# A change to a kernel

A Trainium2 kernel in raw Bass. Each change is traced through the code before it is run; then its result is given, and at the end why.

## The inputs

From the reference program:

~~~python
D_MODEL = 1024
BATCH = 1
SEQ = 512
DEPTH = 2
GLA_HEADS = 4
GLA_DK = 64
GLA_DV = 128
GLA_RANK = 16
GLA_TAU = 16.0
GLA_CHUNK = 64
DIFF_HEADS = 4
DIFF_DH = 64
DIFF_DV = 2 * DIFF_DH
Q_BLOCK = 128
A_QK = GLA_HEADS * GLA_DK
A_V = GLA_HEADS * GLA_DV
B_QK = DIFF_HEADS * 2 * DIFF_DH
B_V = DIFF_HEADS * DIFF_DV
EVEN_IN = 2 * A_QK + 2 * A_V + GLA_RANK + 2 * B_QK + B_V
EVEN_MIX = A_V + B_V
DIL_PATTERNS = ((128, 1), (512, 4), (2048, 16))
DIL_GROUPS = 3
DIL_HEADS = 4
DIL_DH = 128
ODD_IN = DIL_GROUPS * 3 * DIL_HEADS * DIL_DH
ODD_MIX = DIL_HEADS * DIL_DH
D_FF = 2816
CONV_W = 3
EPS = 1e-6
N_EVEN = (DEPTH + 1) // 2
N_ODD = DEPTH // 2
GRID_W = 64
CTX_LEN = 256
HEAD_DIM = 64
ATTN_WIDTH = D_MODEL // 2
N_Q_HEADS = ATTN_WIDTH // HEAD_DIM
N_KV_HEADS = 2
Q_GROUP = N_Q_HEADS // N_KV_HEADS
KV_WIDTH = N_KV_HEADS * HEAD_DIM
ATTN_SCALE = HEAD_DIM ** -0.5
ROPE_THETA = 10000.0
POOL_WINDOWS = (2, 4, 8, 16)
POOL_WIDTH = D_MODEL - ATTN_WIDTH
CHUNK = 128
N_MOD = 9
def setup_inputs(seed=0):
    out = dict(first_inputs(seed))
    for name, value in second_inputs(seed + 1).items():
        if name != "x":
            out[name + "_2"] = value
    return out
def setup_inputs(seed=0):
    import zlib
    import numpy as np
    out = dict(_drawn_inputs(seed))
    spreads = {}
    factors = {'norm_ffn': 2.999,
     'ev_b_a': 2.961,
     'ev_gla_gain': 6.311,
     'ev_dq_gain': 4.566,
     'ev_dk_gain': 4.969,
     'ev_lq1': 6.184,
     'ev_lk1': 8.0,
     'ev_diff_gain': 4.793,
     'od_q_gain': 8.0,
     'od_k_gain': 8.0,
     'ffn_conv_b': 6.192,
     'ctx_2': 8.0,
     'c_ctx_2': 4.253,
     'b_mod_2': 5.589,
     'norm_g_2': 3.245,
     'qk_norm_g_2': 8.0,
     'pool_scale_2': 8.0,
     'v_norm_g_2': 21.575,
     'b_sp_2': 31.081,
     'ev_lq2': 8.0,
     'ev_lk2': 8.0}
    for name, (base, spread) in spreads.items():
        noise = np.random.default_rng([zlib.crc32(name.encode()), seed]).standard_normal(out[name].shape)
        drawn = base * np.exp(spread * noise) if base else spread * noise
        out[name] = __import__('jax').numpy.asarray(drawn.astype(out[name].dtype))
    for name, factor in factors.items():
        out[name] = (out[name] * factor).astype(out[name].dtype)
    return out
~~~

## The kernel

This version passes the check below. Parts that the changes do not touch are left out, as marked.

~~~python
from contextlib import ExitStack
import numpy as np
import concourse.bass as bass
from concourse import mybir
F32 = mybir.dt.float32
F32R = mybir.dt.float32r
U32 = mybir.dt.uint32
ALU = mybir.AluOpType
ACT = mybir.ActivationFunctionType
AX_X = mybir.AxisListType.X
P = 128
D = 1024
DC = D // P
S = 512
TT = S // P
CTX = 256
FF = 2816
FC = FF // P
SLAB = 2048
WPOOL = 512
GROUPS = [(0, 8), (8, 16), (16, FC)]
EPS = 1e-6
N_MOD = 9
DIL = (1, 4, 16)
POOL_WINDOWS = (2, 4, 8, 16)
PLAN = {}
_n = 0
for _name, _k in [("even_in", 13), ("even_out", 4), ("conv0", 34), ("odd_in0", 9), ("odd_in1", 9), ("odd_out", 4),
                  ("conv1", 34), ("ctx_ffn", 34), ("ctx_kv", 1), ("ffn00", 34), ("a_in", 5),
                  ("a_out", 4), ("ffn01", 34), ("ffn10", 34), ("c_in", 8), ("c_out", 4), ("ffn11", 34)]:
    PLAN[_name] = (_n, _k)
    _n += _k
NSLAB = _n
ROUND = {}
for _name, _k in [("even", 1), ("conv0", 3), ("odd", 1), ("conv1", 3), ("ctx_ffn", 3), ("ffn00", 3), ("a", 1),
                  ("ffn01", 3), ("ffn10", 3), ("c", 1), ("ffn11", 3)]:
    for _j in range(_k):
        ROUND[_name, _j] = len(ROUND)
NORM = {n: i for i, n in enumerate(["mix0", "cffn0", "mix1", "cffn1", "ctx0", "m00", "ctx1", "m01", "m02", "m10",
                                    "m11", "m12"])}
NORM_ROUND = {"ctx0": None, "ctx1": ("ctx_ffn", 2), "mix0": None, "cffn0": ("even", 0), "mix1": ("conv0", 2),
              "cffn1": ("odd", 0), "m00": ("conv1", 2), "m01": ("ffn00", 2), "m02": ("a", 0), "m10": ("ffn01", 2),
              "m11": ("ffn10", 2), "m12": ("c", 0)}
RSTD_SLOT = {n: 1 if n == "m00" else 0 for n in NORM}
TOKENS = {n: CTX if n in ("ctx0", "ctx1") else S for n in NORM}
SPLIT = {}
_n = 0
for _name, _k in [("mix0", 8), ("even", 8), ("cffn0", 8), ("conv0", FC), ("mix1", 8), ("odd", 4), ("cffn1", 8),
                  ("conv1", FC), ("ctx0", 8), ("ctx_ffn", FC), ("ctx1", 8), ("m00", 8), ("ffn00", FC), ("m01", 8),
                  ("a", 8), ("m02", 8), ("ffn01", FC), ("m10", 8), ("ffn10", FC), ("m11", 8), ("c", 8), ("m12", 8),
                  ("ffn11", FC)]:
    SPLIT[_name] = (_n, _k)
    _n += _k
PC = {}
_n = 0
for _name, _k in [("eps", 1), ("norm_mix", 16), ("norm_ffn", 16), ("conv_w", 2 * 3 * 2 * FC), ("conv_b", 2 * 2 * FC),
                  ("norm_g", 48), ("b_mod", 144), ("b_a", 2), ("gla_gain", 1), ("dq_gain", 1), ("dk_gain", 1),
                  ("diff_gain", 1), ("lam4", 4), ("odq", 1), ("odk", 1), ("qkn", 2), ("pool_scale", 4),
                  ("v_norm", 8)]:
    PC[_name] = _n
    _n += _k
NPAR = _n
KC_IDENT, KC_M1024, KC_M128, KC_M64, KC_CAUSAL, KC_ONES = 0, 128, 256, 384, 512, 640
NKEEP = 768
KE_GLA, KE_SCAN, NEVEN = 0, 128, 640
KO_NEAR, KO_G1, KO_G2, NODD = 0, 2048, 2176, 2304
KA_ROT, KA_COS, KA_SIN, KA_CNT, NA = 0, 128, 640, 1152, 1152 + 2048
NEG = -1e30
SM_MAX, SM_SUM = 8, 12
LN_EXP_SET = 6
LAMBDA_INIT = 0.2
SILU_CH = {n: FC * i for i, n in enumerate(["conv0", "conv1", "ctx_ffn", "ffn00", "ffn01", "ffn10", "ffn11"])}
CONV_CH = {"conv0": 0, "conv1": FC}
MOD = {"conv0": (0, 0, 1, 0), "conv1": (0, FC, 1, 2 * FC), "ffn00": (0, 2 * FC, 2, 4 * FC),
       "ffn01": (0, 4 * FC, 2, 6 * FC), "ffn10": (16, 6 * FC, 2, 8 * FC)}
NBLOCK = 2 * N_MOD * DC
def build(nc, stream, mod_stream, c_rows, params, xT, ctxT, keep, k_even, k_odd, k_a, w_a2, pool_w, w_spT, b_sp, out):
    def ts(i, n):
        return bass.ts(i, n)
    with ExitStack() as es:
        def sb(name, shape, dt=F32):
            return es.enter_context(nc.sbuf_tensor(name, shape, dt))
        def sem(name):
            return es.enter_context(nc.semaphore(name))
        x = sb("x", [P, DC, S])
        h_hi = sb("h_hi", [P, DC, S], F32R)
        h_lo = sb("h_lo", [P, DC, S], F32R)
        raw = sb("raw", [P, 2, SLAB])
        whi = sb("whi", [P, 2, SLAB], F32R)
        wlo = sb("wlo", [P, 2, SLAB], F32R)
        stg = sb("stg", [P, 2, S])
        sq = sb("sq", [P, 2, S])
        rstd = sb("rstd", [P, 2, S])
        par = sb("par", [P, NPAR])
        kp = sb("kp", [P, NKEEP])
        modT = sb("modT", [P, 144, 2])
        modA = sb("modA", [P, 8, 8])
        gates = sb("gates", [P, 7, 8])
        kctx = sb("kctx", [P, CTX])
        vctx = sb("vctx", [P, 2, P])
        ident_r = sb("ident_r", [P, P], F32R)
        causal_r = sb("causal_r", [P, P], F32R)
        small = sb("small", [P, 64])
        crow = sb("crow", [P, 2, D])
        mraw = sb("mraw", [P, 2, D])
        ident = kp[:, KC_IDENT:KC_IDENT + P]
        causal = kp[:, KC_CAUSAL:KC_CAUSAL + P]
        ones = kp[:, KC_ONES:KC_ONES + P]
        mean_of = {D: kp[:, KC_M1024:KC_M1024 + P], 128: kp[:, KC_M128:KC_M128 + P], 64: kp[:, KC_M64:KC_M64 + P]}
        def scope(tensors):
            made = []
            with ExitStack() as own:
                for name, shape, *dt in tensors:
                    made.append(own.enter_context(nc.sbuf_tensor(name, shape, dt[0] if dt else F32)))
            return made
        mid_hi, mid_lo, sg, cg, cv = scope([
            ("mid_hi", [P, 2, 8, S], F32R), ("mid_lo", [P, 2, 8, S], F32R), ("sg", [P, 2, S]),
            ("cg", [P, 2, S]), ("cv", [P, 2, S])])
        _, cx = scope([("below_cx", [P, 34 * S]), ("cx", [P, DC, CTX])])
        res = {S: x, CTX: cx}
        (aq, ak, sag, bq, bk, av, bv, arT, wa2, ke, gt, decay, attm, gb, kk, kkT, gst) = scope([
            ("aq", [P, 2, S]), ("ak", [P, 2, S]), ("sag", [P, 4, S]), ("bq", [P, 4, S]), ("bk", [P, 4, S]),
            ("av", [P, TT, S]), ("bv", [P, TT, S]), ("arT", [16, S]), ("wa2", [16, 256]), ("ke", [P, NEVEN]),
            ("gt", [P, 4, S]), ("decay", [P, 2, 8]), ("attm", [P, 2, S]), ("gb", [P, 2, S]), ("kk", [P, 2, S]),
            ("kkT", [P, 2, S]), ("gst", [P, 2, 7, P])])
        _, *dtmp = scope([("below", [P, 24 * S + S + 256 + NEVEN + 4 * S + 16 + 2 * S]),
                          ("dP", [P, 2, 2 * S]), ("dW", [P, 2, S]), ("dWT", [P, 2, S])])
        oq, okk, ov, ko, ko_r, oP, oW, oWT, oo = scope([
            ("oq", [P, 6, S]), ("okk", [P, 6, S]), ("ov", [P, 3, TT, 256]), ("ko", [P, NODD]), ("ko_r", [P, NODD], F32R),
            ("oP", [P, 2, 768]), ("oW", [P, 2, 768]), ("oWT", [P, 2, 768]), ("oo", [P, 4, S])])
        qa, kall, vall, pp, pa, pb, pd, ka, wpool, rot, aP, aW, aWT = scope([
            ("qa", [P, 4, S]), ("kall", [P, CTX + S]), ("vall", [P, 6, P]), ("pp", [P, 4, 16 + S]),
            ("pa", [P, 16 + S]), ("pb", [P, 16 + S]), ("pd", [P, 4, S]), ("ka", [P, NA]), ("wpool", [P, 4, P]),
            ("rot", [P, 2, S]), ("aP", [P, 2, 768]), ("aW", [P, 2, 768]), ("aWT", [P, 2, 768])])
        u, vt, wsp, bsp, sv, vss = scope([
            ("u", [P, 8, S]), ("vt", [P, TT, D]), ("wsp", [P, 8, P]), ("bsp", [P, 8, P]), ("sv", [P, 2, S]),
            ("vss", [P, 16])])
        pairs = [es.enter_context(nc.psum_tensor(f"banks{i}", [P, 2, 512], F32)) for i in range(4)]
        flat = [p_[:].rearrange("p b n -> p (b n)") for p_ in pairs]
        bank = [pairs[i // 2][:, i % 2, :] for i in range(8)]
        acc = [[bank[0], bank[1]], [bank[2], bank[3]]]
        aux = bank[4:8]
        raw_loaded = [sem("raw_loaded0"), sem("raw_loaded1")]
        whi_done = sem("whi_done")
        wlo_done = sem("wlo_done")
        wlo_pool_done = sem("wlo_pool_done")
        slab_done = sem("slab_done")
        stg_ready = sem("stg_ready")
        hi_done = sem("hi_done")
        lo_done = sem("lo_done")
        x_written = sem("x_written")
        x_loaded = sem("x_loaded")
        par_loaded = sem("par_loaded")
        stage_loaded = sem("stage_loaded")
        sq_ready = sem("sq_ready")
        stat_done = sem("stat_done")
        rstd_ready = sem("rstd_ready")
        dve_step = sem("dve_step")
        act_step = sem("act_step")
        pool_step = sem("pool_step")
        tap_done = sem("tap_done")
        center_done = sem("center_done")
        silu_done = sem("silu_done")
        ctx_loaded = sem("ctx_loaded")
        mod_loaded = [sem("mod_loaded0"), sem("mod_loaded1")]
        mod_col = sem("mod_col")
        crow_loaded = sem("crow_loaded")
        crow_ready = sem("crow_ready")
        small_ready = sem("small_ready")
        masks_ready = sem("masks_ready")
        stored = sem("stored")
        def att_sems(n):
            return {k: sem(f"{n}_{k}") for k in ("scores", "negmax", "probs", "weights", "turned", "copied", "mixed",
                                                 "taken")}
        def hn_sems(n):
            return {k: sem(f"{n}_{k}") for k in ("sq", "stat", "rstd", "out")}
        sem_diff, sem_odd, sem_a = att_sems("diff"), att_sems("odd"), att_sems("rope")
        hn = hn_sems("hn")
        HN = {}
        n = 0
        for name, k in [("qk", 8), ("gla", 4), ("diff", 4), ("odd0", 12), ("odd1", 12), ("a", 5), ("ctx", 1)]:
            HN[name] = (n, k)
            n += k
        gla = {k: sem(f"gla_{k}") for k in ("la", "abs", "b", "eb", "kk", "turned", "copied", "kv", "state", "att",
                                            "masked", "out", "taken", "lastdiff")}
        lam_sem = {k: sem(f"lam_{k}") for k in ("prod", "sum", "exp")}
        rope = {k: sem(f"rope_{k}") for k in ("rot", "done")}
        poolm = {k: sem(f"poolm_{k}") for k in ("diff", "mixed")}
        cmix = {k: sem(f"cmix_{k}") for k in ("ss", "rs", "v", "mixed", "sv")}
        DIFF_U = [(hd, t) for hd in range(4) for t in range(TT)]
        ODD_U = [(hh, r) for hh in range(2) for r in range(4)]
        A_U = [(hd, t) for hd in range(8) for t in range(TT)]
        def slab_of(name, i=0):
            return PLAN[name][0] + i
        def needs_round(e, norm, c):
            r = NORM_ROUND[norm]
            if r is None:
                e.wait_ge(ctx_loaded if norm == "ctx0" else x_loaded, 16)
            else:
                e.wait_ge(x_written, 8 * ROUND[r] + c + 1)
        def projections_taken(e, name):
            end = PLAN[name][0] + PLAN[name][1]
            e.wait_ge(whi_done, end + 2)
            e.wait_ge(wlo_done, end + 2)
        block = es.enter_context(nc.Block())
        @block.sync
        def _(sp):
            sp.dma_start(x[:], xT.rearrange("(c p) t -> p c t", p=P)).then_inc(x_loaded, 16)
            for s in range(2):
                sp.dma_start(raw[:, s, :], stream[s]).then_inc(raw_loaded[s], 16)
            def load(s, slot, at):
                sp.wait_ge(wlo_done, s - 1)
                sp.wait_ge(wlo_pool_done, s - 1)
                sp.dma_start(raw[:, slot, :], at).then_inc(raw_loaded[slot], 16)
            def loads(a, b):
                with sp.Fori(0, (b - a) // 2) as i:
                    for j in range(2):
                        load(a + j + 2 * i, (a + j) % 2,
                             stream[bass.ds(a + j + 2 * i, 1), :, :].rearrange("a p n -> (a p) n"))
                if (b - a) % 2:
                    load(b - 1, (b - 1) % 2, stream[b - 1])
            first = slab_of("conv1", 30)
            loads(2, first)
            sp.wait_ge(stg_ready, SPLIT["conv1"][0] + FC)
            sp.dma_start(cx[:], ctxT.rearrange("(c p) t -> p c t", p=P)).then_inc(ctx_loaded, 16)
            loads(first, NSLAB)
            sp.wait_ge(x_written, 8 * (ROUND["ffn11", 2] + 1))
            sp.dma_start(out.rearrange("(c p) t -> p c t", p=P), x[:]).then_inc(stored, 16)
            sp.wait_ge(stored, 16)
        @block.tensor
        def _(pe):
            mm = nc.tensor.matmul
            def slab_split(s):
                pe.wait_ge(whi_done, s + 1)
                pe.wait_ge(wlo_done, s + 1)
                pe.wait_ge(wlo_pool_done, s + 1)
            def w_tile(w, slot, kc, j, n=P):
                return w[:, slot, kc * 256 + j * P:kc * 256 + j * P + n]
            def slab_out(s, slot, a_hi, a_lo, K, T, js=(0, 1), split0=None):
                slab_split(s)
                for kc in range(K):
                    if split0 is not None:
                        pe.wait_ge(hi_done, split0 + kc + 1)
                        pe.wait_ge(lo_done, split0 + kc + 1)
                    for j in js:
                        o = acc[slot][j][:, 0:T]
                        hi, lo = w_tile(whi, slot, kc, j), w_tile(wlo, slot, kc, j)
                        mm(o, hi, a_hi[:, kc, 0:T], start=(kc == 0), stop=False)
                        mm(o, hi, a_lo[:, kc, 0:T], start=False, stop=False)
                        last = mm(o, lo, a_hi[:, kc, 0:T], start=False, stop=(kc == K - 1))
                last.then_inc(slab_done, 1)
            def slab_tokens(s, slot, tiles, col0=0, ncol=256):
                slab_split(s)
                for i, tok in enumerate(tiles):
                    o = acc[slot][i // 2][:, 256 * (i % 2):256 * (i % 2) + ncol]
                    for kc in range(DC):
                        w_h = whi[:, slot, kc * 256 + col0:kc * 256 + col0 + ncol]
                        w_l = wlo[:, slot, kc * 256 + col0:kc * 256 + col0 + ncol]
                        a_h, a_l = h_hi[:, kc, tok], h_lo[:, kc, tok]
                        mm(o, a_h, w_h, start=(kc == 0), stop=False)
                        mm(o, a_l, w_h, start=False, stop=False)
                        last = mm(o, a_h, w_l, start=False, stop=(kc == DC - 1))
                last.then_inc(slab_done, 1)
            def slabs(s0, n, a_hi, a_lo, K, T, split0=None):
                peel = min(2, n) if split0 is not None else 0
                for i in range(peel):
                    slab_out(s0 + i, (s0 + i) % 2, a_hi, a_lo, K, T, split0=split0 if i == 0 else None)
                if (n - peel) // 2 > 1:
                    with pe.Fori(0, (n - peel) // 2) as i:
                        for j in range(2):
                            s = s0 + peel + j
                            slab_out(s + 2 * i, s % 2, a_hi, a_lo, K, T)
                    rest = s0 + peel + (n - peel) // 2 * 2
                else:
                    rest = s0 + peel
                for s in range(rest, s0 + n):
                    slab_out(s, s % 2, a_hi, a_lo, K, T)
            def stat(norm, c, T):
                n = 8 * NORM[norm] + c
                pe.wait_ge(sq_ready, n + 1)
                mm(aux[0][:, 0:T], mean_of[D], sq[:, n % 2, 0:T], start=(c == 0), stop=(c == 7)).then_inc(stat_done, 1)
            def slabs_and_stats(s0, a_hi, a_lo, K, T, norm, split0=None):
                for i in range(4):
                    slab_out(s0 + i, (s0 + i) % 2, a_hi, a_lo, K, T, split0=split0 if i == 0 else None)
                    if norm and i == 1 and NORM[norm]:
                        pe.wait_ge(rstd_ready, NORM[norm])
                    if norm and i >= 1:
                        stat(norm, 2 * i - 2, TOKENS[norm])
                        stat(norm, 2 * i - 1, TOKENS[norm])
                if norm:
                    stat(norm, 6, TOKENS[norm])
                    stat(norm, 7, TOKENS[norm])
            def ffn(name, split_h, T, norm, early=None):
                s, n0 = slab_of(name), SPLIT[name][0]
                slabs(s, 8, h_hi, h_lo, DC, T, split0=SPLIT[split_h][0])
                slabs(s + 8, 8, h_hi, h_lo, DC, T)
                slabs(s + 16, 4, mid_hi[:, 0], mid_lo[:, 0], 8, T, split0=n0)
                slabs(s + 20, 6, h_hi, h_lo, DC, T)
                slabs(s + 26, 4, mid_hi[:, 1], mid_lo[:, 1], 8, T, split0=n0 + 8)
                if early:
                    for c in range(8):
                        stat(early, c, TOKENS[early])
                slabs_and_stats(s + 30, mid_hi[:, 0], mid_lo[:, 0], 6, T, norm, split0=n0 + 16)
            def head_stats(name, tiles, width, T=S):
                for i in tiles:
                    n = HN[name][0] + i
                    pe.wait_ge(hn["sq"], n + 1)
                    mm(aux[n % 2][:, 0:T], mean_of[width], sq[:, n % 2, 0:T], start=True, stop=True)\
                        .then_inc(hn["stat"], 1)
            def attention(sems, n0, end, scores, nblocks, w_ap, mix):
                def score(n):
                    if n >= n0 + 2:
                        pe.wait_ge(sems["probs"], n - 1)
                    scores(n, acc[n % 2]).then_inc(sems["scores"], 1)
                def turn(n):
                    pe.wait_ge(sems["weights"], n + 1)
                    if n >= 1:
                        pe.wait_ge(sems["copied"], n)
                    for b in range(nblocks(n)):
                        last = nc.tensor.transpose(aux[b // 4][:, (b % 4) * P:(b % 4) * P + P],
                                                   w_ap[:, n % 2, b * P:(b + 1) * P], ident)
                    last.then_inc(sems["turned"], 1)
                def mixed(n):
                    pe.wait_ge(sems["copied"], n + 1)
                    mix(n).then_inc(sems["mixed"], 1)
# ... lines 326 to 334 left out
            def masked(dst, lhsT, rhs, col, mask):
                mm(dst, lhsT, rhs, start=True, stop=False)
                w = mask.shape[1]
                return mm(dst[:, col:col + w], ident_r[:], mask, start=False, stop=True)
# ... lines 339 to 341 left out
            s = slab_of("even_in")
            slab_out(s, s % 2, h_hi, h_lo, DC, S, js=(0,), split0=SPLIT["mix0"][0])
            slabs(s + 1, 5, h_hi, h_lo, DC, S)
            for i in range(6, 9):
                slab_out(s + i, (s + i) % 2, h_hi, h_lo, DC, S)
                head_stats("qk", [2 * i - 12, 2 * i - 11], 64)
            toks = [slice(t * P, (t + 1) * P) for t in range(TT)]
# ... lines 349 to 374 left out
            def gla_att(hd):
                p, b = hd // 2, 64 * (hd % 2)
                if hd >= 2:
                    pe.wait_ge(gla["masked"], hd - 1)
                for t in range(TT):
                    tk = slice(t * P, (t + 1) * P)
                    last = mm(aux[hd % 2][:, tk], ak[b:b + 64, p, tk], aq[b:b + 64, p, tk], start=True, stop=True)
                last.then_inc(gla["att"], 1)
# ... lines 383 to 406 left out
            def diff_scores(n, dst):
                hd, t = DIFF_U[n]
                for c in range(2):
                    last = masked(dst[c][:, 0:(t + 1) * P], bq[64 * c:64 * c + 64, hd, t * P:(t + 1) * P],
                                  bk[64 * c:64 * c + 64, hd, 0:(t + 1) * P], t * P, causal_r[:])
                return last
            def diff_mix(n):
                hd, t = DIFF_U[n]
                if t == 0 and hd >= 2:
                    pe.wait_ge(sem_diff["taken"], hd - 1)
                for b in range(t + 1):
                    last = mm(aux[2 + hd % 2][:, t * P:(t + 1) * P], bv[:, b, hd * P:(hd + 1) * P],
                              dtmp[2][:, n % 2, b * P:(b + 1) * P], start=(b == 0), stop=(b == t))
                return last
            pe.wait_ge(masks_ready, 2)
            attention(sem_diff, 0, 16, diff_scores, lambda n: DIFF_U[n][1] + 1, dtmp[1], diff_mix)
            head_stats("diff", range(4), 128)
            slabs_and_stats(slab_of("even_out"), h_hi, h_lo, DC, S, "cffn0", split0=SPLIT["even"][0])
            ffn("conv0", "cffn0", S, "mix1")
            for ps in range(2):
                s = slab_of(f"odd_in{ps}")
                for i in range(6):
                    slab_out(s + i, (s + i) % 2, h_hi, h_lo, DC, S, split0=SPLIT["mix1"][0] if ps + i == 0 else None)
                    if i:
                        head_stats(f"odd{ps}", [2 * i - 2, 2 * i - 1], 128)
# ... lines 432 to 438 left out
                def odd_scores(n, dst):
                    hh, r = ODD_U[n % 8]
                    masked(dst[0], oq[:, hh, r:S:4], okk[:, hh, :], 0, ko_r[:, KO_NEAR + r * S:KO_NEAR + (r + 1) * S])
                    for g, k in ((1, KO_G1), (2, KO_G2)):
                        last = masked(dst[1][:, (g - 1) * P:g * P], oq[:, 2 * g + hh, r:S:4],
                                      okk[:, 2 * g + hh, r:S:4], 0, ko_r[:, k:k + P])
                    return last
                def odd_mix(n):
                    hh, r = ODD_U[n % 8]
                    if r == 0 and n // 4 >= 2:
                        pe.wait_ge(sem_odd["taken"], n // 4 - 1)
                    o = aux[2 + hh % 2][:, r * P:(r + 1) * P]
                    for b in range(6):
                        v = ov[:, 0, b, hh * P:(hh + 1) * P] if b < 4 else ov[:, b - 3, r, hh * P:(hh + 1) * P]
                        last = mm(o, v, oWT[:, n % 2, b * P:(b + 1) * P], start=(b == 0), stop=(b == 5))
                    return last
# ... lines 455 to 457 left out
            ffn("conv1", "cffn1", S, "m00", early="ctx0")
            ffn("ctx_ffn", "ctx0", CTX, "ctx1")
            s = slab_of("ctx_kv")
            split0 = SPLIT["ctx1"][0]
            slab_split(s)
            slot = s % 2
            for kc in range(DC):
                pe.wait_ge(hi_done, split0 + kc + 1)
                pe.wait_ge(lo_done, split0 + kc + 1)
                o = acc[slot][0][:, 0:CTX]
                mm(o, w_tile(whi, slot, kc, 0), h_hi[:, kc, 0:CTX], start=(kc == 0), stop=False)
                mm(o, w_tile(whi, slot, kc, 0), h_lo[:, kc, 0:CTX], start=False, stop=False)
                mm(o, w_tile(wlo, slot, kc, 0), h_hi[:, kc, 0:CTX], start=False, stop=(kc == 7))
            for i in range(2):
                o = acc[slot][1][:, P * i:P * i + P]
                for kc in range(DC):
                    a_h, a_l = h_hi[:, kc, i * P:(i + 1) * P], h_lo[:, kc, i * P:(i + 1) * P]
                    mm(o, a_h, w_tile(whi, slot, kc, 1), start=(kc == 0), stop=False)
# ... lines 476 to 479 left out
            s = slab_of("a_in")
            slab_out(s, s % 2, h_hi, h_lo, DC, S, split0=SPLIT["m01"][0])
            slab_out(s + 1, (s + 1) % 2, h_hi, h_lo, DC, S)
            head_stats("a", [0, 1], 64)
            slot = (s + 2) % 2
            slab_split(s + 2)
            for kc in range(DC):
                o = acc[slot][0][:]
                mm(o, w_tile(whi, slot, kc, 0), h_hi[:, kc, :], start=(kc == 0), stop=False)
                mm(o, w_tile(whi, slot, kc, 0), h_lo[:, kc, :], start=False, stop=False)
                mm(o, w_tile(wlo, slot, kc, 0), h_hi[:, kc, :], start=False, stop=(kc == 7))
            for i in range(4):
                o = acc[slot][1][:, P * i:P * i + P]
                for kc in range(DC):
                    a_h, a_l = h_hi[:, kc, i * P:(i + 1) * P], h_lo[:, kc, i * P:(i + 1) * P]
                    mm(o, a_h, w_tile(whi, slot, kc, 1), start=(kc == 0), stop=False)
# ... lines 496 to 499 left out
            def rotate(i):
                pe.wait_ge(hn["out"], HN["a"][0] + i + 1)
                if i >= 2:
                    pe.wait_ge(rope["done"], i - 1)
                src = qa[:, i, :] if i < 4 else kall[:, CTX:]
                mm(aux[2 + i % 2][:], ka[:, KA_ROT:KA_ROT + P], src, start=True, stop=True).then_inc(rope["rot"], 1)
            head_stats("a", [2, 3], 64)
            rotate(0)
            rotate(1)
            slab_out(s + 3, (s + 3) % 2, h_hi, h_lo, DC, S)
            head_stats("a", [4], 64)
            rotate(2)
            rotate(3)
            slab_out(s + 4, (s + 4) % 2, h_hi, h_lo, DC, S)
            head_stats("ctx", [0], 64, CTX)
            rotate(4)
            projections_taken(pe, "a_in")
            pe.wait_ge(rope["done"], 5)
            pe.wait_ge(hn["out"], HN["ctx"][0] + 1)
            def a_scores(n, dst):
                hd, t = A_U[n]
                b = 64 * (hd // 4)
                q = qa[b:b + 64, hd % 4, t * P:(t + 1) * P]
                mm(dst[0][:], q, kall[b:b + 64, 0:512], start=True, stop=True)
                return mm(dst[1][:, 0:256], q, kall[b:b + 64, 512:768], start=True, stop=True)
            def a_mix(n):
                hd, t = A_U[n]
                b = 64 * (hd // 4)
                if t == 0 and hd >= 2:
                    pe.wait_ge(sem_a["taken"], hd - 1)
                for k in range(6):
                    last = mm(aux[2 + hd % 2][b:b + 64, t * P:(t + 1) * P], vall[:, k, b:b + 64],
                              aWT[:, n % 2, k * P:(k + 1) * P], start=(k == 0), stop=(k == 5))
                return last
# ... lines 534 to 538 left out
            pe.wait_ge(stg_ready, SPLIT["a"][0] + 8)
            slabs_and_stats(slab_of("a_out"), h_hi, h_lo, DC, S, "m02", split0=SPLIT["a"][0])
            ffn("ffn01", "m02", S, "m10")
            ffn("ffn10", "m10", S, "m11")
            s = slab_of("c_in")
            slab_out(s, s % 2, h_hi, h_lo, DC, S, split0=SPLIT["m11"][0])
            for i in range(1, 4):
                slab_out(s + i, (s + i) % 2, h_hi, h_lo, DC, S)
            for i in range(4):
                slab_tokens(s + 4 + i, (s + 4 + i) % 2, toks)
            pe.wait_ge(cmix["v"], TT)
            pe.wait_ge(stage_loaded, 112)
            for g in range(8):
# ... lines 552 to 556 left out
                last.then_inc(cmix["mixed"], 1)
            slabs_and_stats(slab_of("c_out"), h_hi, h_lo, DC, S, "m12", split0=SPLIT["c"][0])
            ffn("ffn11", "m12", S, None)
        @block.scalar
        def _(act):
            step = [0]
            def link(ins):
                step[0] += 1
                ins.then_inc(act_step, 1)
                act.wait_ge(act_step, step[0])
            A = nc.scalar.activation
            def split_next(s, i2=0):
                if s + 2 < NSLAB:
                    act.wait_ge(raw_loaded[s % 2], 16 * ((s + 2) // 2 + 1) + 8 * i2)
                    act.wait_ge(slab_done, s + 1 + i2)
                    A(whi[:, s % 2, :], raw[:, s % 2, :], ACT.Copy).then_inc(whi_done, 1)
            def square(norm, c, T):
                needs_round(act, norm, c)
                n = 8 * NORM[norm] + c
                if n >= 2:
                    act.wait_ge(stat_done, n - 1)
                A(sq[:, n % 2, 0:T], res[T][:, c, :], ACT.Square).then_inc(sq_ready, 1)
            def load_ln_exp():
                act.add_instruction(mybir.InstLoadActFuncSet(act_func_set_id=LN_EXP_SET,
                                                             name=nc.get_next_instruction_name(),
                                                             engine=mybir.EngineType.Activation))
            def inv_rms(src, tmp, dst):
                link(A(tmp, src, ACT.Ln, bias=par[:, PC["eps"]:PC["eps"] + 1]))
                return A(dst, tmp, ACT.Exp, scale=-0.5)
            def norm(name, T):
                inverse(name, T)
                normed_hi(name, T)
            def normed_hi(name, T):
                for c in range(8):
                    split_hi(SPLIT[name][0] + c, h_hi[:, c, 0:T], T)
            def inverse(name, T):
                k = NORM[name]
                load_ln_exp()
                act.wait_ge(stat_done, 8 * k + 8)
                if hn_count[0]:
                    act.wait_ge(hn["out"], hn_count[0])
                r = rstd[:, RSTD_SLOT[name], 0:T]
                inv_rms(aux[0][:, 0:T], r, r).then_inc(rstd_ready, 1)
            hn_count = [0]
            def split_hi(n, dst, T=S):
                act.wait_ge(stg_ready, n + 1)
                A(dst, stg[:, n % 2, 0:T], ACT.Copy).then_inc(hi_done, 1)
            def head_square(n, src, T=S):
                if n >= 2:
                    act.wait_ge(hn["stat"], n - 1)
                A(sq[:, n % 2, 0:T], src, ACT.Square).then_inc(hn["sq"], 1)
            def head_inverse(n, T=S):
                act.wait_ge(hn["stat"], n + 1)
                if n >= 2:
                    act.wait_ge(hn["out"], n - 1)
                r = rstd[:, n % 2, 0:T]
                inv_rms(aux[n % 2][:, 0:T], r, r).then_inc(hn["rstd"], 1)
            def head_step(name, i, s, srcs):
                n = HN[name][0] + i
                for k in range(n - 2, n):
                    if k >= HN[name][0]:
                        head_inverse(k)
                act.wait_ge(whi_done, s + 3)
                for j, src in enumerate(srcs):
                    if j:
                        act.wait_ge(wlo_done, s + 3)
                    head_square(n + j, src)
                hn_count[0] = n + len(srcs)
            def head_norm(name, srcs, ready):
                n0 = HN[name][0]
                cnt = len(srcs)
                for i in range(cnt + 1):
                    if i < cnt:
                        ready(i)
                        head_square(n0 + i, srcs[i])
                    if i:
                        head_inverse(n0 + i - 1)
                hn_count[0] = n0 + cnt
            def mod_load(m, used, i2, per):
                act.wait_ge(mod_col, used + 2 * i2)
                if isinstance(i2, int):
                    src = mod_stream[m]
                else:
                    src = mod_stream[bass.ds(m + per * i2, 1), :, :].rearrange("a p n -> (a p) n")
                act.dma_start(mraw[:, m % 2], src).then_inc(mod_loaded[m % 2], 16)
            def ffn(name, kind, T, layer, norm_name, early=None):
                s0, n0 = slab_of(name), SPLIT[name][0]
                def chunk(s, slot, c, i2, n, dst):
# ... lines 645 to 651 left out
                    if kind == "conv":
                        wc = PC["conv_w"] + layer * 3 * 2 * FC
                        bc = PC["conv_b"] + layer * 2 * FC
                        act.wait_ge(stg_ready, n - 1 + i2)
                        A(cg[:, b, 0:T], g, ACT.Identity, scale=par[:, bass.ds(wc + 2 * 2 * FC + c + i2, 1)],
                          bias=par[:, bass.ds(bc + c + i2, 1)]).then_inc(center_done, 1)
                        A(cv[:, b, 0:T], v, ACT.Identity, scale=par[:, bass.ds(wc + 2 * 2 * FC + FC + c + i2, 1)],
                          bias=par[:, bass.ds(bc + FC + c + i2, 1)]).then_inc(center_done, 1)
                    else:
                        act.wait_ge(stg_ready, n - 1 + i2)
                        A(sg[:, b, 0:T], g, ACT.Silu).then_inc(silu_done, 1)
                    split_next(s, i2)
                    if mods:
                        mod_load(m + 1, q, i2, per)
                    if kind == "conv":
                        act.wait_ge(tap_done, 4 * (CONV_CH[name] + c) + 2 + 4 * i2)
                        A(sg[:, b, 0:T], cg[:, b, 0:T], ACT.Silu).then_inc(silu_done, 1)
                    act.wait_ge(stg_ready, n + 1 + i2)
                    A(dst, stg[:, b, 0:T], ACT.Copy).then_inc(hi_done, 1)
                    if mods and per == 2 and m + 2 < NBLOCK:
                        mod_load(m + 2, q + 1, i2, per)
                def up(s, c0, cnt, slot_mid):
                    assert (n0 + c0) % 2 == 0
                    tail = 2 if name in MOD and MOD[name][1] + MOD[name][2] * (c0 + cnt - MOD[name][0]) == NBLOCK else 0
                    for j in range(2):
                        chunk(s + j, (s + j) % 2, c0 + j, 0, n0 + c0 + j, mid_hi[:, slot_mid, j, 0:T])
                    with act.Fori(0, (cnt - tail) // 2 - 1) as i:
                        for j in range(2):
                            chunk(s + 2 + j, (s + j) % 2, c0 + 2 + j, 2 * i, n0 + c0 + 2 + j,
                                  mid_hi[:, slot_mid, bass.ds(2 * i + 2 + j, 1), 0:T])
                    for j in range(cnt - tail, cnt):
                        chunk(s + j, (s + j) % 2, c0 + j, 0, n0 + c0 + j, mid_hi[:, slot_mid, j, 0:T])
                up(s0, 0, 8, 0)
                up(s0 + 8, 8, 8, 1)
# ... lines 686 to 695 left out
            def last_round(s0, norm_name, T):
                for i in range(4):
                    split_next(s0 + i)
                    if norm_name:
                        square(norm_name, 2 * i, TOKENS[norm_name])
                        square(norm_name, 2 * i + 1, TOKENS[norm_name])
            def attention(sems, n0, end, width, ncomp, scale, p_ap, wt_ap):
                def expo(n):
                    act.wait_ge(sems["negmax"], n + 1)
                    if n >= n0 + 2:
                        act.wait_ge(sems["weights"], n - 1)
                    b = n % 2
                    for c in range(ncomp):
                        w = width(n)
                        last = A(p_ap[:, b, c * S:c * S + w], flat[b][:, c * S:c * S + w], ACT.Exp, scale=scale,
                                 bias=small[:, SM_MAX + 2 * b + c:SM_MAX + 2 * b + c + 1],
                                 accum_out=small[:, SM_SUM + 4 * b + c:SM_SUM + 4 * b + c + 1])
                    last.then_inc(sems["probs"], 1)
                def copy(n):
                    act.wait_ge(sems["turned"], n + 1)
                    if n >= 2:
                        act.wait_ge(sems["mixed"], n - 1)
                    w = width(n)
                    A(wt_ap[:, n % 2, 0:w], flat[2][:, 0:w], ACT.Copy).then_inc(sems["copied"], 1)
# ... lines 720 to 724 left out
            def take(name, i, dst, w=S):
                s = slab_of(name, i)
                act.wait_ge(slab_done, s + 1)
                if dst is not None:
                    A(dst, acc[s % 2][0][0:dst.shape[0], 0:w], ACT.Copy)
                split_next(s)
# ... lines 731 to 826 left out
            inverse("m00", S)
            ffn("ctx_ffn", "swiglu", CTX, 0, "ctx1")
            norm("ctx1", CTX)
            take("ctx_kv", 0, kctx[:], w=CTX)
            normed_hi("m00", S)
            ffn("ffn00", "swiglu", S, 0, "m01")
# ... lines 833 to 836 left out
            for i in range(2):
                take("a_in", i, qa[:, 2 * i, :])
                head_step("a", 2 * i, slab_of("a_in", i), [qa[:, 2 * i, :], qa[:, 2 * i + 1, :]])
            take("a_in", 2, kall[:, CTX:])
            head_step("a", 4, slab_of("a_in", 2), [kall[:, CTX:]])
            take("a_in", 3, pp[:, 0, 8:8 + S])
            head_inverse(HN["a"][0] + 4)
            head_square(HN["ctx"][0], kctx[:], CTX)
            take("a_in", 4, pp[:, 2, 8:8 + S])
            head_inverse(HN["ctx"][0], CTX)
            hn_count[0] += 1
            projections_taken(act, "a_in")
# ... lines 849 to 890 left out
        def _(dve):
            V = nc.vector
            step = [0]
            def link(ins):
                step[0] += 1
                ins.then_inc(dve_step, 1)
                dve.wait_ge(dve_step, step[0])
            WD = SLAB - WPOOL
            def split_next(s, i2=0):
                if s + 2 < NSLAB:
                    dve.wait_ge(whi_done, s + 3 + i2)
                    dve.wait_ge(slab_done, s + 1 + i2)
                    V.tensor_tensor(wlo[:, s % 2, 0:WD], raw[:, s % 2, 0:WD], whi[:, s % 2, 0:WD].bitcast(F32),
                                    ALU.subtract).then_inc(wlo_done, 1)
            def stg_free(n):
                if n >= 2:
                    dve.wait_ge(hi_done, n - 1)
                    dve.wait_ge(lo_done, n - 1)
# ... lines 909 to 938 left out
            def mod_column(name, q, i2=0):
                cm, m0, per, q0 = MOD[name]
                m, w = (m0 + (q - q0) // 2, q % 2) if per == 1 else (m0 + q - q0, 0)
                dve.wait_ge(mod_loaded[m % 2], 16 * (m // 2 + 1) + 8 * per * i2)
                if q:
                    dve.wait_ge(mod_col, q + 2 * i2)
                V.scalar_tensor_tensor(out=flat[3], in0=mraw[:, m % 2], scalar=1.0, in1=crow[:, w], op0=ALU.mult,
                                       op1=ALU.mult, accum_out=modT[:, bass.ds(m + per * i2, 1), w])\
                    .then_inc(mod_col, 1)
            def mod_bias(name):
                cm, m0, per, q0 = MOD[name]
                n = per * (FC - cm)
                dve.wait_ge(mod_col, q0 + 2 * (FC - cm))
                b0 = PC["b_mod"] + m0
                for w in range(2 if per == 1 else 1):
                    link(V.tensor_tensor(modT[:, m0:m0 + n, w], modT[:, m0:m0 + n, w], par[:, b0:b0 + n], ALU.add))
            adapted = [0]
            def adapt(norms, halves):
                for n, ly, j, w in norms:
                    k = 72 * ly + 8 * (3 * j + 1)
                    g = par[:, PC["norm_g"] + 24 * ly + 8 * j:PC["norm_g"] + 24 * ly + 8 * j + 8]
                    V.scalar_tensor_tensor(out=modA[:, n, :], in0=modT[:, k:k + 8, w], scalar=1.0, in1=g, op0=ALU.add,
                                           op1=ALU.mult).then_inc(small_ready, 1)
                for n, ly, j, w in halves:
                    k = 72 * ly + 8 * (3 * j + 2)
                    V.tensor_scalar(gates[:, n, :], modT[:, k:k + 8, w], 1.0 if j == 1 else 0.5, None, ALU.mult)\
                        .then_inc(small_ready, 1)
                adapted[0] += len(norms) + len(halves)
                dve.wait_ge(small_ready, 1 + adapted[0])
            def ffn(name, kind, T, layer, gate, early=None):
                s0, n0 = slab_of(name), SPLIT[name][0]
                def chunk(s, slot, c, i2, n):
                    b = n % 2
                    g, v = acc[slot][0], acc[slot][1]
                    if kind == "conv":
                        wc = PC["conv_w"] + layer * 3 * 2 * FC
                        k0 = CONV_CH[name] + c
                        for h, (buf, ps) in enumerate(((cg, g), (cv, v))):
                            dve.wait_ge(center_done, 2 * k0 + h + 1 + 2 * i2)
                            for tap, sh in ((1, 1), (0, 2)):
# ... lines 979 to 985 left out
                        dve.wait_ge(tap_done, 4 * k0 + 4 + 4 * i2)
                        right = cv[:, b, 0:T]
                    else:
                        right = v[:, 0:T]
                    dve.wait_ge(silu_done, SILU_CH[name] + c + 1 + i2)
                    dve.wait_ge(hi_done, n - 1 + i2)
                    dve.wait_ge(lo_done, n - 1 + i2)
                    V.tensor_tensor(stg[:, b, 0:T], sg[:, b, 0:T], right, ALU.mult).then_inc(stg_ready, 1)
                    if kind != "conv":
                        split_next(s, i2)
# ... lines 996 to 999 left out
                def up(s, c0, cnt):
                    for j in range(2):
                        chunk(s + j, (s + j) % 2, c0 + j, 0, n0 + c0 + j)
                    with dve.Fori(0, cnt // 2 - 1) as i:
                        for j in range(2):
                            chunk(s + 2 + j, (s + j) % 2, c0 + 2 + j, 2 * i, n0 + c0 + 2 + j)
                def round_(s, r, a=0, b=4):
                    for i in range(a, b):
                        residual((s, i), r, T, gate)
# ... lines 1009 to 1019 left out
            def head_out(name, i, src, gain, dst, T=S):
                n = HN[name][0] + i
                dve.wait_ge(hn["rstd"], n + 1)
                V.scalar_tensor_tensor(out=dst, in0=src, scalar=gain, in1=rstd[:, n % 2, 0:T], op0=ALU.mult,
                                       op1=ALU.mult).then_inc(hn["out"], 1)
            def head_norm(name, srcs, gain):
                for i, src in enumerate(srcs):
                    head_out(name, i, src, gain, src)
# ... lines 1028 to 1070 left out
            def take(name, i, dst, w=S):
                s = slab_of(name, i)
                dve.wait_ge(slab_done, s + 1)
                if dst is not None:
                    V.tensor_copy(dst, acc[s % 2][1][:, 0:w])
                split_next(s)
# ... lines 1077 to 1095 left out
            def qk_out(i):
                t_ = (bq, bk)[i // 4][:, i % 4, :]
                g = PC["dq_gain"] if i < 4 else PC["dk_gain"]
                head_out("qk", i, t_, par[:, g:g + 1], t_)
# ... lines 1100 to 1177 left out
            def diff_after(n):
                hd, t = DIFF_U[n]
                if t == TT - 1:
                    dve.wait_ge(sem_diff["mixed"], n + 1)
                    V.tensor_copy(bq[:, hd, :], aux[2 + hd % 2][:]).then_inc(sem_diff["taken"], 1)
            attention(sem_diff, 0, 16, 2, 0.125, dtmp[0], dtmp[1], lambda n: DIFF_U[n][1] + 1, diff_after)
            dve.wait_ge(sem_diff["taken"], 4)
            def free(i):
                stg_free(n0 + 4 + i)
# ... lines 1187 to 1202 left out
                def odd_out(i):
                    qk, j, g = (oq, okk)[i % 2], 2 * (i // 2), (PC["odq"], PC["odk"])[i % 2]
                    for k in range(2):
                        head_out(f"odd{ps}", 2 * i + k, qk[:, j + k, :], par[:, g:g + 1], qk[:, j + k, :])
# ... lines 1207 to 1221 left out
                def odd_after(n):
                    hh, r = ODD_U[n % 8]
                    if r == 3:
                        dve.wait_ge(sem_odd["mixed"], n + 1)
                        V.tensor_copy(oo[:, n // 4, :].rearrange("p (n r) -> p r n", r=4),
                                      aux[2 + hh][:].rearrange("p (r n) -> p r n", r=4)).then_inc(sem_odd["taken"], 1)
# ... lines 1228 to 1236 left out
            def before_last_round():
                adapt([(0, 0, 0, 1), (1, 0, 1, 1), (2, 0, 0, 0), (3, 0, 1, 0)],
                      [(0, 0, 0, 1), (1, 0, 0, 0)])
                norm("ctx0", CTX, lambda c: modA[:, 0, c:c + 1], (0, 1))
            ffn("conv1", "conv", S, 1, None, early=before_last_round)
            ffn("ctx_ffn", "swiglu", CTX, 0, 0)
            norm("ctx1", CTX, lambda c: modA[:, 1, c:c + 1], (24, 1))
            norm("m00", S, lambda c: modA[:, 2, c:c + 1], (0, 0), chunks=range(2))
            take("ctx_kv", 0, vctx[:].rearrange("p t n -> p (t n)"), w=CTX)
            qn = PC["qkn"]
            norm("m00", S, lambda c: modA[:, 2, c:c + 1], (0, 0), chunks=range(2, 8))
# ... lines 1248 to 1254 left out
            def a_out(i):
                t_ = qa[:, i, :] if i < 4 else kall[:, CTX:]
                g = qn if i < 4 else qn + 1
                head_out("a", i, t_, par[:, g:g + 1], t_)
            def rotary(i):
                t_ = qa[:, i, :] if i < 4 else kall[:, CTX:]
                dve.wait_ge(rope["rot"], i + 1)
                if i:
                    dve.wait_ge(rope["done"], i)
                link(V.tensor_tensor(rot[:, 0, :], aux[2 + i % 2][:], ka[:, KA_SIN:KA_SIN + S], ALU.mult))
                link(V.tensor_tensor(rot[:, 1, :], t_, ka[:, KA_COS:KA_COS + S], ALU.mult))
                V.tensor_tensor(t_, rot[:, 0, :], rot[:, 1, :], ALU.add).then_inc(rope["done"], 1)
# ... lines 1267 to 1281 left out
            rotary(4)
            head_out("ctx", 0, kctx[:], par[:, qn + 1:qn + 2], kall[:, 0:CTX], CTX)
            projections_taken(dve, "a_in")
            def a_after(n):
                hd, t = A_U[n]
                if t == TT - 1:
                    b = 64 * (hd // 4)
                    dve.wait_ge(sem_a["mixed"], n + 1)
                    V.tensor_copy(qa[b:b + 64, hd % 4, :], aux[2 + hd % 2][b:b + 64, :]).then_inc(sem_a["taken"], 1)
# ... lines 1291 to 1336 left out
        def _(pool):
            G = nc.gpsimd
            WD = SLAB - WPOOL
            step = [0]
            def link(ins):
                step[0] += 1
                ins.then_inc(pool_step, 1)
                pool.wait_ge(pool_step, step[0])
            def split_w(slot, whi_at, done_at):
                pool.wait_ge(whi_done, whi_at)
                if done_at is not None:
                    pool.wait_ge(slab_done, done_at)
                G.tensor_tensor(wlo[:, slot, WD:], raw[:, slot, WD:], whi[:, slot, WD:].bitcast(F32), ALU.subtract)\
                    .then_inc(wlo_pool_done, 1)
            def splits(s0, n):
                loop = max(0, min(n, NSLAB - 2 - s0)) // 2
                if loop > 1:
                    with pool.Fori(0, loop) as i:
                        for j in range(2):
                            split_w((s0 + j) % 2, s0 + j + 3 + 2 * i, s0 + j + 1 + 2 * i)
                else:
                    loop = 0
                for s in range(s0 + 2 * loop, s0 + n):
                    if s + 2 < NSLAB:
                        split_w(s % 2, s + 3, s + 1)
            def split_h(name, T=S, first=0, count=8):
                for c in range(first, first + count):
                    n = SPLIT[name][0] + c
                    pool.wait_ge(hi_done, n + 1)
                    G.tensor_tensor(h_lo[:, c, 0:T], stg[:, n % 2, 0:T], h_hi[:, c, 0:T].bitcast(F32), ALU.subtract)\
                        .then_inc(lo_done, 1)
            def ffn(name, T, early=None):
                s0, n0 = slab_of(name), SPLIT[name][0]
                def up(s, c0, cnt, slot_mid):
                    with pool.Fori(0, cnt // 2) as i:
                        for j in range(2):
                            split_w((s + j) % 2, s + j + 3 + 2 * i, s + j + 1 + 2 * i)
                            pool.wait_ge(hi_done, n0 + c0 + j + 1 + 2 * i)
                            G.tensor_tensor(mid_lo[:, slot_mid, bass.ds(2 * i + j, 1), 0:T],
                                            stg[:, (n0 + c0 + j) % 2, 0:T].unsqueeze(1),
                                            mid_hi[:, slot_mid, bass.ds(2 * i + j, 1), 0:T].bitcast(F32),
                                            ALU.subtract).then_inc(lo_done, 1)
                up(s0, 0, 8, 0)
# ... lines 1380 to 1400 left out
            ffn("conv1", S, early="ctx0")
            ffn("ctx_ffn", CTX)
            split_h("ctx1", CTX)
            splits(slab_of("ctx_kv"), 1)
            split_h("m00", S)
# ... lines 1406 to 1410 left out
            W = 16 + S
# ... lines 1412 to 1434 left out
def columns(a):
    a = np.asarray(a, np.float32).reshape(-1)
    if a.size < P:
        a = np.concatenate([a, np.zeros(P - a.size, np.float32)])
    return a.reshape(-1, P).T
def slab(w, cols):
    part = np.concatenate([w[:, a:b] for a, b in cols], axis=1)
    out = np.zeros((8 * P, 256), np.float32)
    out[:part.shape[0], :part.shape[1]] = part
    return out.reshape(8, P, 256).transpose(1, 0, 2).reshape(P, SLAB)
def ffn_slabs(up, down):
    def ups(a, b):
        return [slab(up, [(c * P, c * P + P), (FF + c * P, FF + c * P + P)]) for c in range(a, b)]
    def downs(a, b):
        return [slab(down[a * P:b * P], [(256 * i, 256 * i + 256)]) for i in range(4)]
    (a0, b0), (a1, b1), (a2, b2) = GROUPS
    return ups(a0, b0) + ups(a1, b1) + downs(a0, b0) + ups(a2, b2) + downs(a1, b1) + downs(a2, b2)
def wide(w, at, n):
    return [slab(w, [(at + 256 * i, at + 256 * i + 256)]) for i in range(n)]
# ... lines 1454 to 1483 left out
def modulation_stream(w_mod):
    w = np.asarray(w_mod).reshape(2, D, N_MOD * DC, P).transpose(0, 2, 3, 1)
    return np.ascontiguousarray(w).reshape(NBLOCK, P, D)
def parameter_table(i):
    g = {k: np.asarray(v) for k, v in i.items()}
    def both(a):
        return np.concatenate([a.reshape(-1), a.reshape(-1)])
# ... lines 1491 to 1542 left out
def kernel(**inputs):
# ... lines 1544 to 1562 left out
    aps = {n: nc.dram_tensor(n, a.shape, mybir.dt.from_np(a.dtype), kind="ExternalInput").ap()
           for n, a in arrays.items()}
    out = nc.dram_tensor("out", (D, S), F32, kind="ExternalOutput").ap()
# ... lines 1566 to 1569 left out
~~~

## The check

Each version is built for the chip and then run in the instruction-level simulator with its race detector on. The run must end, and the outputs must be finite and agree with the reference within bounds. A version can fail by a data race, a semaphore race, a deadlock, NaN or inf, wrong values, a read of memory that it has not written, or a refusal by the build. The simulator fills memory that was never written with NaN and refuses most reads of bytes that still belong to an earlier tile. The race detector takes semaphore waits and drains, with what follows from them, as order. Queue order serves between TensorE's matmuls and transposes, except in the row-tile case below; on another engine it does not order a compute instruction's write after an earlier compute instruction's read, whatever the distance. It also counts as data races, when nothing orders them, two engines on one PSUM bank and 32-partition quadrant, reads included; two matmuls from different row tiles of one tiling mode into one bank and quadrant; and two Pool instructions in which different Q7 cores both read or both write the same 16 partitions, the cores being counted from each operand's start partition. A wait on an engine's compute instruction covers its earlier compute instructions. Most reads of SBUF or PSUM bytes last written under another tensor's name are refused, padding included.

## Change 1, to the kernel above

~~~diff
--- before.py
+++ after.py
@@ -113,7 +113,8 @@
                 for name, shape, *dt in tensors:
                     made.append(own.enter_context(nc.sbuf_tensor(name, shape, dt[0] if dt else F32)))
             return made
-        mid_hi, mid_lo, sg, cg, cv = scope([
+        _, mid_hi, mid_lo, sg, cg, cv = scope([
+            ("below_mid", [P, 456]),
             ("mid_hi", [P, 2, 8, S], F32R), ("mid_lo", [P, 2, 8, S], F32R), ("sg", [P, 2, S]),
             ("cg", [P, 2, S]), ("cv", [P, 2, S])])
         _, cx = scope([("below_cx", [P, 34 * S]), ("cx", [P, DC, CTX])])
~~~

### Trace

1. The only hunk puts `("below_mid", [P, 456])` first in the scope of the FFN temporaries. No instruction, semaphore, PSUM bank or index changes. `mid_hi`, `mid_lo`, `sg`, `cg` and `cv` move up by 456 floats (1824 bytes) per partition. Every other scope keeps its offsets, `cx` included, since `below_cx` is still `34 * S`.

2. Layout, in floats from the common base. `scope` closes its stack before the next one opens, so all scopes start at the same base.
   Before: `mid_hi` 0..8192, `mid_lo` 8192..16384, `sg` 16384..17408, `cg` 17408..18432, `cv` 18432..19456.
   After: `mid_hi` 456..8648, `mid_lo` 8648..16840, `sg` 16840..17864, `cg` 17864..18888, `cv` 18888..19912.
   `cx` starts at 34*512 = 17408 and holds 8*256 = 2048 floats, so it covers 17408..19456. Formerly `sg` ended exactly where `cx` began.

3. Is there room? The scope of `aq` to `gst` is 37*512 + 256 + 640 + 16 + 1792 = 21648 floats. The FFN scope now reaches 19912, below that peak, so the allocation does not grow. All five tensors keep their shapes and dtypes, and 1824 is a multiple of 4, so the operand alignment is legal.

4. Does the load of `cx` meet live `sg`, `cg` or `cv` of conv1? The sync queue waits `stg_ready >= SPLIT["conv1"][0] + FC` before `sp.dma_start(cx[:], ...)`. The last increment comes from the multiply that reads `sg[:, b, 0:T]` and `cv`, after `silu_done` and `tap_done`. All conv1 uses of those buffers lie before it, so this closes, at the new addresses too.

5. Is `sg` used while `cx` is live? `ffn("ctx_ffn", "swiglu", CTX, ...)` runs with T = 256, and `A(sg[:, b, 0:T], g, ACT.Silu)` writes `sg`. For b = 0 the bytes are 16840..17096, clear of `cx`. For b = 1 they are 16840+512 = 17352..17608. The part 17408..17608 is `cx[:, 0, 0:200]`. At the old offset b = 1 was 16896..17152, below `cx`.

6. Which trips do that? SPLIT of ctx_ffn starts at 8+8+8+22+8+4+8+22+8 = 96, an even number. Chunk c=0 has n=96, b=0. Chunk c=1 has n=97, b=1, and hits `cx` first. Within the loop c=3, 5, 7 follow, then 9..15 in the second group and 17, 19, 21 in the third.

7. Is the first such write a race with an earlier reader of `cx`? The readers are `square("ctx0", 0, ...)` on ScalarE and the ctx0 norm on VectorE. `inverse` waits `stat_done >= 8 * k + 8`, which follows TensorE's wait on `sq_ready`, so the square is complete. Chunk 1 waits `stg_ready >= n - 1` = 96, which counts all eight ctx0 norm outputs. The DMA write is behind `needs_round`'s wait on `ctx_loaded`. No unordered pair arises at this write.

8. Who reads `cx[:, 0, :]` next? The down slabs of group 0 lead to `residual((s, i), r, T, gate)` with T = CTX. Its body is left out, but `res = {S: x, CTX: cx}` names the target, and a residual update needs the old chunk. VectorE has by then passed `silu_done` for chunks up to 15, so the `sg` writes are complete. Columns 0..199 of chunk 0 were last written under the name `sg` by chunk 15. The load of `cx` was earlier, and nothing printed restores it. The check refuses that read. Were it let through, the values would be SiLU outputs instead of the context.

9. Could another overlap fail earlier? `mid_hi` slot 1 now reaches 8648, over the start of `wsp` (8192..9216). Slot 1 is consumed by slabs s+26..s+29, before slot 0's last use at s+30..s+33. The stage-load waits are left out, so nothing is concluded from them. `cg` and `cv` serve only conv, which does not run while `cx` is live. In ffn00, `sg` is used at width 512, but `cx` was last needed by the ctx1 norm.

10. Could a race precede the read? The later `sg` write of chunk 17 against the round-0 update of `cx` comes after the residual's first read of chunk 0. That update is already refused.

11. Forecast: the fault met on every schedule is the overlap of `sg[:, 1, 0:256]` with `cx[:, 0, 0:200]` during ctx_ffn. It should appear as a read of `cx` bytes that hold another tensor's data, at the first residual round. Wrong context values would be the fallback symptom, and a race is less likely to come first.

Verdict before the run: it reads memory that it has not written, or goes out of bounds (chance of passing: 3 in 100).

### Result

The version read memory that it had not written, or went out of bounds.

~~~text
RuntimeError: Attempt to read data for sbuf tensor cx (id: 34) accessed memory that's potentially conflicting with
  - sg (line 114, 
~~~

## Trying a fix

Steps 5 and 8 found it: the message's `cx` (id 34) is the residual's operand, and its cut list, starting at line 114, likely names `sg`. The repair must lift `cx` by the same 456 floats, which keeps `below_mid` and the old spacing.

~~~diff
--- before.py
+++ after.py
@@ -118,5 +118,5 @@
             ("mid_hi", [P, 2, 8, S], F32R), ("mid_lo", [P, 2, 8, S], F32R), ("sg", [P, 2, S]),
             ("cg", [P, 2, S]), ("cv", [P, 2, S])])
-        _, cx = scope([("below_cx", [P, 34 * S]), ("cx", [P, DC, CTX])])
+        _, cx = scope([("below_cx", [P, 34 * S + 456]), ("cx", [P, DC, CTX])])
         res = {S: x, CTX: cx}
         (aq, ak, sag, bq, bk, av, bv, arT, wa2, ke, gt, decay, attm, gb, kk, kkT, gst) = scope([
~~~

`cx` moves to 17864..19912, so `sg` ends exactly where it starts, and `cx` again covers just `cg` and `cv`, idle during ctx_ffn. The scope stays below the peak of 21648 floats. The load's wait on `stg_ready` still closes conv1's uses. The remaining risk is a stage load with a left-out wait that met the old FFN offsets safely; the printed loads' tensors mostly stay over the same slot of `mid_lo`. Chance of passing: 90 in 100.

The patched version passed the check.

The pass confirms that moving `cx` with the FFN temporaries cures the overlap, with no order added, nothing given up and the pad kept; the patched version was not run on a chip. The try says that the list "likely names `sg`" and starts at line 114, but the message prints "- sg (line 114, ": `sg` is named, and by the hunk's numbering 114 is the line in `scope` that makes `sg`, as it makes every tensor of the scopes. The repair need not be a lift of 456 floats: 200 would already clear `sg[:, 1, 0:256]`, which ends at 17608, while 456 also restores the old spacing. "the residual's operand" guesses at a left-out body. "the printed loads' tensors" is wrong: the stage loads are left out.

## Why change 1 failed

The deciding rule is the check's: most reads of bytes last written under another tensor's name are refused. Before the change no wait kept `sg` off the live context. Only the offsets did, because the hand-written `34 * S` in `below_cx` was the sum of what lay below `cg`. The message names no instruction, so the reader is only likely the residual.

A chip would compute wrong values too: the same bytes would hold SiLU values in place of context (not run).

The trace in hindsight. Steps 5 and 8 decided it: the new range of `sg` for b = 1, and the lack of any printed reload before the context is read again. Step 5 says bytes for its range of b = 0, where the numbers are floats, as in step 2. Steps 8 and 10 rest on the left-out body of `residual`; the message confirms the pair `cx` and `sg`, but not the reading instruction. The doubt in step 9, `mid_hi` slot 1 now reaching into `wsp`, is present in the patched version as well, which keeps `below_mid`; that run met no failure there. Steps 7 and 10 expected no earlier race, and none was reported first.

To carry over. When a pad or a changed size moves tensors inside one of several scopes laid over the same SBUF bytes, recompute each moved range against every tensor of the other scopes that is live while the moved one is used, at the widths and slots used then.
